# Retimed slot schedule for the PEER query passes, key scoring, sample top-k choices and the quadrant fold

A Trainium2 kernel in raw Bass, reviewed for correctness before it was run.

## The reference

~~~python
import jax, jax.numpy as jnp
from jax import lax
import numpy as np
D_MODEL = 1024
BATCH = 1
SEQ = 1024
DEPTH = 1
DEC_BATCH = 1
DEC_SEQ = 32
PAST_LEN = 1024
CHUNK = 64
D_MIX = D_MODEL
D_RET = D_MIX // 2
H_RET = 4
DK_RET = D_RET // H_RET
DV_RET = DK_RET
D_CONV = D_MIX - D_RET
CONV_W = 3
D_IN = 4 * D_RET + 3 * D_CONV
ROPE_THETA = 10000.0
RMS_EPS = 1e-6
PEER_HEADS = 8
N_KEYS = 128
N_EXPERTS = N_KEYS * N_KEYS
PEER_TOPK = 16
D_KEY = 256
D_KEY_HALF = D_KEY // 2
PEER_BLOCK = 256
kernel_name = "hybrid_retention_shortconv_peer_stream_step"
def rms_scale(x):
    xf = x.astype(jnp.float32)
    return xf * lax.rsqrt(jnp.mean(xf * xf, axis=-1, keepdims=True) + RMS_EPS)
def rmsnorm(x, g):
    return (rms_scale(x) * g.astype(jnp.float32)).astype(x.dtype)
def retention_log_decay():
    return np.log1p(-np.exp2(-5.0 - np.arange(H_RET))).astype(np.float32)
def rotary(x, pos):
    half = x.shape[-1] // 2
    inv = ROPE_THETA ** (-jnp.arange(half, dtype=jnp.float32) / half)
    ang = pos.astype(jnp.float32)[:, None] * inv[None, :]
    cos = jnp.cos(ang).astype(x.dtype)
    sin = jnp.sin(ang).astype(x.dtype)
    x1, x2 = x[..., :half], x[..., half:]
    return jnp.concatenate([x1 * cos - x2 * sin, x1 * sin + x2 * cos], axis=-1)
def retention_block(state, q, k, v):
    L = q.shape[2]
    lg = jnp.asarray(retention_log_decay())
    idx = jnp.arange(L, dtype=jnp.float32)
    dist = jnp.abs(idx[:, None] - idx[None, :])
    intra_decay = jnp.exp(lg[:, None, None] * dist).astype(q.dtype)
    q_decay = jnp.exp(lg[:, None] * (idx + 1.0)).astype(q.dtype)
    k_decay = jnp.exp(lg[:, None] * (L - 1.0 - idx)).astype(q.dtype)
    chunk_decay = jnp.exp(lg * L).astype(q.dtype)
    scores = jnp.einsum('bhid,bhjd->bhij', q, k) * intra_decay
    o = (jnp.einsum('bhij,bhje->bhie', scores, v)
         + jnp.einsum('bhid,bhde->bhie', q * q_decay[..., None], state))
    new_state = (chunk_decay[:, None, None] * state
                 + jnp.einsum('bhjd,bhje->bhde', k * k_decay[..., None], v))
    return o, new_state
def retention(state, q, k, v):
    B, H, L, _ = q.shape
    if L <= CHUNK:
        return retention_block(state, q, k, v)
    n = L // CHUNK
    def to_chunks(t):
        return jnp.moveaxis(t.reshape(B, H, n, CHUNK, t.shape[-1]), 2, 0)
    def step(s, qkv):
        o, s_new = retention_block(s, qkv[0], qkv[1], qkv[2])
        return s_new, o
    s_fin, o = lax.scan(step, state, (to_chunks(q), to_chunks(k), to_chunks(v)))
    o = jnp.moveaxis(o, 0, 2).reshape(B, H, L, v.shape[-1])
    return o, s_fin
def short_conv(buf, u, w):
    L = u.shape[1]
    ext = jnp.concatenate([buf.astype(u.dtype), u], axis=1)
    y = w[0] * ext[:, 0:L]
    for j in range(1, CONV_W):
        y = y + w[j] * ext[:, j:j + L]
    return y, ext[:, L:]
def peer(x, wq, keys1, keys2, u_tab, v_tab):
    shp = x.shape
    xt = x.reshape(-1, shp[-1])
    T = xt.shape[0]
    n_blk = -(-T // PEER_BLOCK)
    pad = n_blk * PEER_BLOCK - T
    xt = jnp.pad(xt, ((0, pad), (0, 0))).reshape(n_blk, PEER_BLOCK, shp[-1])
    def block(xb):
        q = (xb @ wq).reshape(PEER_BLOCK, PEER_HEADS, 2, D_KEY_HALF)
        s1 = jnp.einsum('thd,hnd->thn', q[:, :, 0], keys1)
        s2 = jnp.einsum('thd,hnd->thn', q[:, :, 1], keys2)
        v1, i1 = lax.top_k(s1, PEER_TOPK)
        v2, i2 = lax.top_k(s2, PEER_TOPK)
        cand = (v1[..., :, None] + v2[..., None, :]).reshape(PEER_BLOCK, PEER_HEADS, PEER_TOPK * PEER_TOPK)
        cidx = (i1[..., :, None] * N_KEYS + i2[..., None, :]).reshape(PEER_BLOCK, PEER_HEADS, PEER_TOPK * PEER_TOPK)
        top_s, sel = lax.top_k(cand, PEER_TOPK)
        eidx = jnp.take_along_axis(cidx, sel, axis=-1)
        gate = jax.nn.softmax(top_s.astype(jnp.float32), axis=-1).astype(xb.dtype)
        act = jax.nn.gelu(jnp.einsum('td,thkd->thk', xb, u_tab[eidx]))
        return jnp.einsum('thk,thkd->td', gate * act, v_tab[eidx])
    out = lax.map(block, xt)
    return out.reshape(-1, shp[-1])[:T].reshape(shp)
def layer(x, ret_state, conv_buf, pos0, g_mix, w_in, conv_w, w_out, g_ffn, wq, keys1, keys2, u_tab, v_tab):
    B, L, _ = x.shape
    h = rmsnorm(x, g_mix)
    proj = h @ w_in
    q, k, v, g, gb, gc, hc = jnp.split(
        proj, [D_RET, 2 * D_RET, 3 * D_RET, 4 * D_RET, 4 * D_RET + D_CONV, 4 * D_RET + 2 * D_CONV], axis=-1)
    def heads(t):
        return t.reshape(B, L, H_RET, -1).transpose(0, 2, 1, 3)
    pos = pos0 + jnp.arange(L, dtype=jnp.int32)
    q = rotary(heads(q), pos) * (DK_RET ** -0.5)
    k = rotary(heads(k), pos)
    o, ret_new = retention(ret_state, q, k, heads(v))
    o = rms_scale(o).astype(x.dtype)
    o = o.transpose(0, 2, 1, 3).reshape(B, L, D_RET) * jax.nn.silu(g)
    conv_y, conv_new = short_conv(conv_buf, gc * hc, conv_w)
    c = gb * conv_y
    x = x + jnp.concatenate([o, c], axis=-1) @ w_out
    x = x + peer(rmsnorm(x, g_ffn), wq, keys1, keys2, u_tab, v_tab)
    return x, ret_new, conv_new
def setup_inputs(seed: int = 0) -> dict:
    key = jax.random.key(seed)
    ks = jax.random.split(key, 16)
    nrm = jax.random.normal
    f32 = jnp.float32
    return {
        "x_prompt": nrm(ks[0], (BATCH, SEQ, D_MODEL), f32),
        "x_sample": nrm(ks[1], (DEC_BATCH, DEC_SEQ, D_MODEL), f32),
        "state_ret": nrm(ks[2], (DEPTH, DEC_BATCH, H_RET, DK_RET, DV_RET), f32),
        "state_conv": nrm(ks[3], (DEPTH, DEC_BATCH, CONV_W - 1, D_CONV), f32),
        "norm_mix_g": 1.0 + 0.02 * nrm(ks[4], (DEPTH, D_MODEL), f32),
        "w_in": nrm(ks[5], (DEPTH, D_MODEL, D_IN), f32) * D_MODEL ** -0.5,
        "conv_w": nrm(ks[6], (DEPTH, CONV_W, D_CONV), f32) * CONV_W ** -0.5,
        "w_out": nrm(ks[7], (DEPTH, D_MIX, D_MODEL), f32) * D_MIX ** -0.5,
        "norm_ffn_g": 1.0 + 0.02 * nrm(ks[8], (DEPTH, D_MODEL), f32),
        "peer_wq": nrm(ks[9], (DEPTH, D_MODEL, PEER_HEADS * D_KEY), f32) * D_MODEL ** -0.5,
        "peer_keys1": nrm(ks[10], (DEPTH, PEER_HEADS, N_KEYS, D_KEY_HALF), f32) * D_KEY_HALF ** -0.5,
        "peer_keys2": nrm(ks[11], (DEPTH, PEER_HEADS, N_KEYS, D_KEY_HALF), f32) * D_KEY_HALF ** -0.5,
        "peer_u": nrm(ks[12], (DEPTH, N_EXPERTS, D_MODEL), f32) * D_MODEL ** -0.5,
        "peer_v": nrm(ks[13], (DEPTH, N_EXPERTS, D_MODEL), f32) * PEER_HEADS ** -0.5,
        "norm_final_g": 1.0 + 0.02 * nrm(ks[14], (D_MODEL,), f32),
    }
def reference(x_prompt, x_sample, state_ret, state_conv, norm_mix_g, w_in, conv_w, w_out,
              norm_ffn_g, peer_wq, peer_keys1, peer_keys2, peer_u, peer_v, norm_final_g):
    yp, ys = x_prompt, x_sample
    bp = x_prompt.shape[0]
    rp_list, cp_list, rs_list, cs_list = [], [], [], []
    for l in range(DEPTH):
        w = (norm_mix_g[l], w_in[l], conv_w[l], w_out[l], norm_ffn_g[l],
             peer_wq[l], peer_keys1[l], peer_keys2[l], peer_u[l], peer_v[l])
        r0 = jnp.zeros((bp, H_RET, DK_RET, DV_RET), x_prompt.dtype)
        c0 = jnp.zeros((bp, CONV_W - 1, D_CONV), x_prompt.dtype)
        yp, rp, cp = layer(yp, r0, c0, 0, *w)
        ys, rs, cs = layer(ys, state_ret[l].astype(x_sample.dtype), state_conv[l], PAST_LEN, *w)
        rp_list.append(rp)
        cp_list.append(cp)
        rs_list.append(rs)
        cs_list.append(cs)
    y_prompt = rmsnorm(yp, norm_final_g)
    y_sample = rmsnorm(ys, norm_final_g)
    new_state_ret_prompt = jnp.stack(rp_list)
    new_state_conv_prompt = jnp.stack(cp_list)
    new_state_ret_sample = jnp.stack(rs_list)
    new_state_conv_sample = jnp.stack(cs_list)
    return (y_prompt, y_sample, new_state_ret_prompt, new_state_conv_prompt, new_state_ret_sample, new_state_conv_sample)
_drawn_inputs = setup_inputs
def setup_inputs(seed=0):
    import zlib
    import numpy as np
    out = dict(_drawn_inputs(seed))
    spreads = {}
    factors = {'norm_ffn_g': 2.89, 'norm_final_g': 2.874}
    for name, (base, spread) in spreads.items():
        noise = np.random.default_rng([zlib.crc32(name.encode()), seed]).standard_normal(out[name].shape)
        drawn = base * np.exp(spread * noise) if base else spread * noise
        out[name] = __import__('jax').numpy.asarray(drawn.astype(out[name].dtype))
    for name, factor in factors.items():
        out[name] = (out[name] * factor).astype(out[name].dtype)
    return out
~~~

## The kernel before

This version passed the check below.

Parts that the change does not touch are left out, as marked.

~~~python
from contextlib import ExitStack
import concourse.bass as bass
from concourse import mybir
F32 = mybir.dt.float32
I32 = mybir.dt.int32
U32 = mybir.dt.uint32
ALU = mybir.AluOpType
ACT = mybir.ActivationFunctionType
AX_X = mybir.AxisListType.X
P = 128
D = 1024
KC = D // P
SEQ = 1024
DEC = 32
TOK = SEQ + DEC
TILES = SEQ // P
SAMPLE = TILES
H = 4
RET = H * P
CH = (D - RET) // P
PH = 8
BLK = 2 * PH
NK = 128
TOPK = 16
STEPS = PH * TOPK
QUADS = P // DEC
TOTAL = TILES * STEPS + STEPS // QUADS
RING = 7
BUFFERS = 3
UNIT = 256
RET_UNITS = 4 * RET // UNIT
CONV_UNITS = 3 * CH
EPS = 1e-6
LOWEST = -3.0e38
GROUPS = [(0, 1), (2, 3), (4, 5), (6, 7, SAMPLE)]
ORDERS = [(0, 1), (2, 3), (4, 5), (SAMPLE, 6, 7)]
RANK = {t: r for r, t in enumerate(t for order in ORDERS for t in order)}
FIRST = -2 * STEPS
LAST = TOTAL + 16
USE_AT = [24, 64, 24, 24]
USE_EVERY = 4
MIX_EVERY = 22
QUADS_AT = 7 * STEPS + 40
def rows_of(t):
    return P if t < SAMPLE else DEC
def group_of(t):
    return min(t // 2, len(GROUPS) - 1)
def base_of(j):
    return 2 * STEPS * (j - 1)
def width(j):
    return sum(rows_of(t) for t in GROUPS[j])
def column(t):
    return P * (t - GROUPS[group_of(t)][0])
def place(t):
    return ORDERS[group_of(t)].index(t)
def first_use_at(j):
    return base_of(j) + USE_AT[j]
def conv_at(j):
    return first_use_at(j) + USE_EVERY * RET_UNITS * (1 if j == 0 else len(GROUPS[j]))
def mix_at(t):
    j = group_of(t)
    if t == 1:
        return 4
    return conv_at(j) + (24 if j in (1, 2) else 4) + MIX_EVERY * place(t)
def out_at(t):
    j = group_of(t)
    return max(mix_at(t) + 22, conv_at(j) + USE_EVERY * CONV_UNITS + 2 + 10 * place(t))
def x_turn_at(t):
    if t < 2:
        return first_use_at(0) - 4 + 16 * t
    return first_use_at(group_of(t)) - 10 + 4 * place(t)
def residual_stays(t):
    return t < 2 or t in (2, 4)
def waits_aside(t):
    return t in (3, 7)
def aside_until(t):
    return STEPS * (t - 2) + 2
TURNS = [(x_turn_at(t), t, "x") for t in RANK]
TURNS += [(out_at(0) + 10, 0, "first"), (mix_at(1) + 23, 0, "xn"), (out_at(1) + 13, 1, "xn")]
for j in range(1, len(GROUPS)):
    TURNS += [(out_at(ORDERS[j][-1]) + 12 + 3 * place(t), t, "xn") for t in ORDERS[j]]
TURNS.sort()
def x_turn(t):
    return [x[1:] for x in TURNS].index((t, "x"))
def last_turn_at(j):
    return max(x[0] for x in TURNS if group_of(x[1]) == j and x[2] == "xn")
PASSES = [(0, 0, (0,), -130, 4, 0), (0, 1, (0,), -106, 4, 0), (0, 2, (0,), 12, 3, 1), (0, 3, (0,), 22, 2, 1)]
PASSES += [(0, h, (0, 1), 43 + 14 * (h - 4), 3, 0) for h in range(4, PH)]
PASSES += [(0, h, (1,), 96 + 7 * h, 3, 0) for h in range(4)]
for j in range(1, len(GROUPS)):
    PASSES += [(j, h, GROUPS[j], last_turn_at(j) + 5 + 15 * h, 2, 0) for h in range(PH)]
SCORES = [(h, t) for _, h, tiles, *_ in PASSES for t in tiles]
CHOICES = [c for c in SCORES if c[1] != SAMPLE] + [c for c in SCORES if c[1] == SAMPLE]
def score(h, t):
    return SCORES.index((h, t))
def pick(h, t):
    return CHOICES.index((h, t))
def pass_of(h, t):
    return [n for n, p in enumerate(PASSES) if p[1] == h and t in p[2]][0]
def pass_end(n):
    return PASSES[n][3] + -(-2 * KC // PASSES[n][4])
def copy_at(n):
    return pass_end(n) + (PASSES[n][4] == 2)
def keys_at(h, t):
    n = pass_of(h, t)
    return copy_at(n) + 1 + (3 if t == SAMPLE else 7 * PASSES[n][2].index(t))
def scores_at(h, t):
    return keys_at(h, t) + (1 if PASSES[pass_of(h, t)][4] > 2 else 2)
def choose_at(h, t):
    if (h, t) == (1, 0):
        return 0
    return choose_at(PH - 1, t - 1) + 7 * (h + 1) if t == SAMPLE else scores_at(h, t) + 1
def passes_before(slot):
    return sum(p[3] < slot for p in PASSES)
def copies_before(slot):
    return sum(1 + (n == 0 or width(p[0]) > 2 * P) for n, p in enumerate(PASSES) if p[3] < slot)
def copied(n):
    return copies_before(PASSES[n][3] + 1)
def scores_before(slot):
    return sum(keys_at(h, t) < slot for h, t in SCORES)
def turns_before(slot):
    return sum(x[0] < slot for x in TURNS)
def uses_of(j):
    out = []
    for u in range(RET_UNITS):
        if j == 0:
            out.append(("ret", u, 0, first_use_at(0) + USE_EVERY * u))
            out.append(("ret", u, 1, [out_at(0) + 9, -118, -114, -110, 0, 1, 2, 3][u]))
            continue
        for i, t in enumerate(GROUPS[j]):
            out.append(("ret", u, t, first_use_at(j) + USE_EVERY * (u * len(GROUPS[j]) + i)))
    for v in range(CONV_UNITS):
        out.append(("ChB"[v % 3], v, None, conv_at(j) + USE_EVERY * v))
    return sorted(out, key=lambda x: x[3])
USES = [uses_of(j) for j in range(len(GROUPS))]
USES_BEFORE = [sum(len(u) for u in USES[:j]) for j in range(len(GROUPS) + 1)]
def use_at(j, kind, unit, t=None):
    return [x[:3] for x in USES[j]].index((kind, unit, t))
def bank_index(j, q):
    return q % 3 if j == 0 and USES[0][q][3] < 0 else 0
def bank_before(j, q):
    return max((p for p in range(q) if bank_index(j, p) == bank_index(j, q)), default=None)
def taken_at(slot):
    kinds = [x[0] in ("ret", "C") for x in USES[0] if x[3] < slot]
    return sum(kinds), len(kinds) - sum(kinds)
def taken(j, q):
    flat = [x[0] for u in USES[:j] for x in u] + [x[0] for x in USES[j][:q + 1]]
    by_act = flat[-1] in ("ret", "C")
    return "act" if by_act else "dve", sum((k in ("ret", "C")) == by_act for k in flat)
def taken_all(j):
    flat = [x[0] for u in USES[:j + 1] for x in u]
    by_act = sum(k in ("ret", "C") for k in flat)
    return by_act, len(flat) - by_act
STREAM = sorted(
    [(USES[j][use_at(j, "ret", u, GROUPS[j][0])][3], 0, "ret", j, u) for j in range(1, 4) for u in range(RET_UNITS)]
    + [(USES[j][use_at(j, "ChB"[2 * i % 3], 2 * i)][3], 0, "conv", j, i) for j in range(4) for i in range(CONV_UNITS // 2)]
    + [(USES[0][use_at(0, "ret", RING, t)][3], 0, "ret", 0, t) for t in GROUPS[0]]
    + [(p[3], 1, "wq", n, p[1]) for n, p in enumerate(PASSES)])
ITEM = {x[2:]: i for i, x in enumerate(STREAM)}
def batches_of(t):
    if t == 0:
        return [(h, h) for h in range(PH)]
    if t == 1:
        return [(0, 0), (1, 1), (2, 3), (4, 7)]
    if t in (2, 6):
        return [(0, 1), (2, 3), (4, 5), (6, 7)]
    if t == SAMPLE:
        return [(0, 7)]
    return [(0, 3), (4, 7)]
GATES = sorted(((t, first, last) for t in range(TILES + 1) for first, last in batches_of(t)),
               key=lambda b: pick(b[2], b[0]))
def gates_ready(t, h):
    return [n for n, b in enumerate(GATES) if b[0] == t and b[1] <= h <= b[2]][0] + 1
def layer_kernel(nc, xT, x, w_ret, w_conv, w_out, wq, keysT, uv, g_mix, g_ffn, g_fin, conv_par,
                 ret_state, cos_sin, decay_p, decay_s, edge_p, edge_s, block_decay, ident, sel, iota,
                 y, out_ret_p, out_ret_s, out_conv_p, out_conv_s):
    with ExitStack() as ctx:
        def sb(name, shape, dt=F32):
            return ctx.enter_context(nc.sbuf_tensor(name, shape, dt))
        def sem(name):
            return ctx.enter_context(nc.semaphore(name))
        wide = max(width(j) for j in range(len(GROUPS)))
        ring = sb("ring", [P, RING, 2 * D])
        w_out_sb = sb("w_out_sb", [P, KC, D])
        keys_sb = sb("keys_sb", [P, BLK, NK])
        stream = sb("stream", [P, BUFFERS, 2 * D])
        xn_in = sb("xn_in", [P, KC * wide])
        qkvg = sb("qkvg", [P, 2, 4 * RET])
        conv_out = sb("conv_out", [P, CH, wide])
        conv_tmp = sb("conv_tmp", [P, 2, wide + 4])
        turn = sb("turn", [P, KC * wide])
        qT = sb("qT", [P, 4 * P])
        scores = sb("scores", [P, 2, NK])
        pairs_left = sb("pairs_left", [P, 2, 2 * NK])
        top_v = sb("top_v", [P, 2, TOPK])
        top_i = sb("top_i", [P, 2, TOPK], U32)
        top_f = sb("top_f", [P, 2, TOPK])
        best_v = sb("best_v", [P, TOPK])
        best_i = sb("best_i", [P, TOPK], U32)
        half_i = sb("half_i", [P, TOPK, 2], U32)
        half_f = sb("half_f", [P, TOPK, 2])
        pick_f = sb("pick_f", [P, TOPK])
        idx = sb("idx", [P, 4, STEPS], I32)
        gate = sb("gate", [P, 4, STEPS])
        reduced = sb("reduced", [P, 2, PH])
        x1 = sb("x1", [P, 2, D])
        xn = sb("xn", [P, 3, D])
        dots = sb("dots", [P, RING])
        weights = sb("weights", [P, RING])
        g_ffn_sb = sb("g_ffn_sb", [P, D])
        g_fin_sb = sb("g_fin_sb", [P, D])
        ident_sb = sb("ident_sb", [P, P])
        iota_sb = sb("iota_sb", [P, TOPK])
        decay_p_sb = sb("decay_p_sb", [P, H, P])
        decay_s_sb = sb("decay_s_sb", [DEC, H, DEC])
        edge_p_sb = sb("edge_p_sb", [P, 2, H])
        edge_s_sb = sb("edge_s_sb", [DEC, 2, H])
        cs_sb = sb("cs_sb", [P, 2, P])
        state_p = sb("state_p", [P, H, P])
        state_s = sb("state_s", [P, H, P])
        eps_sb = sb("eps_sb", [P, 1])
        g_mix_sb = sb("g_mix_sb", [P, KC])
        par = sb("par", [P, CH, 5])
        new_tail = sb("new_tail", [P, CH, 2, 2])
        stat = sb("stat", [P, 10])
        rot = turn[:, 0:D].rearrange("p (g c) -> p g c", g=2 * H)
        swap = turn[:, D:2 * D].rearrange("p (g c) -> p g c", g=2 * H)
        qkT = swap
        ret_o = rot[:, 0:H, :]
        gate_c = conv_tmp[:, 0, :]
        conv_y = conv_tmp[:, 0, :]
        taps = conv_tmp[:, 1, :]
        pairs = pairs_left[:, 0, :].rearrange("p (i j) -> p i j", i=TOPK)
        left = pairs_left[:, 1, :]
        hot = pairs_left[:, :, :].rearrange("p a b -> p (a b)")
        sum_T = [xn[:, t % 3, :].rearrange("p (k t) -> p k t", k=KC) for t in range(TILES + 1)]
        folded_T = xn[:, 0, 0:KC * DEC].rearrange("p (k t) -> p k t", k=KC)
        def xn_of_group(j):
            return xn_in[:, 0:KC * width(j)].rearrange("p (k c) -> p k c", k=KC)
        def xnT_of_group(j):
            return turn[:, 0:KC * width(j)].rearrange("p (k c) -> p k c", k=KC)
        def qk_of(t):
            return qkvg[:, t % 2, 0:2 * RET] if t < SAMPLE else x1[:, 0, :]
        def vg_of(t):
            return qkvg[:, t % 2, 2 * RET:] if t < SAMPLE else xn[:, 0, :]
        def k_dec_of(t):
            return qk_of(t)[:, 0:RET].rearrange("p (h c) -> p h c", h=H)
        def decayed_of(t):
            return qk_of(t)[:, RET:].rearrange("p (h c) -> p h c", h=H)
        def gatedT_of(t):
            return vg_of(t)[:, RET:].rearrange("p (h c) -> p h c", h=H)
        def x1_of(t):
            return x1[:, t % 2, :] if t < SAMPLE else xn_in[:, 0:D]
        def xn_of(t):
            return xn[:, t % 3, :] if t < SAMPLE else xn_in[:, D:2 * D]
        def scores_of(t, h):
            if t < SAMPLE:
                return scores[:, :, :]
            return qkvg[:, 0, h * 2 * NK:(h + 1) * 2 * NK].rearrange("p (s k) -> p s k", s=2)
        def cs_of(t):
            return state_s[:, 0:2, :] if t == 1 else cs_sb[:, :, :]
        def x_hat_of(t):
            return qk_of(t)
        def x_of(t):
            if waits_aside(t):
                return conv_out[:, :, :].rearrange("p c n -> p (c n)")[:, 0:D]
            return x1[:, t % 2, :] if residual_stays(t) else qk_of(t)
        def residual_in(eng, t):
            if waits_aside(t):
                eng.wait_ge(x_moved, sum(waits_aside(i) for i in range(t + 1)))
            elif t == SAMPLE:
                eng.wait_ge(x_in[2], 16)
            else:
                eng.wait_ge(x_in[t % 2], 16 * sum(i % 2 == t % 2 and not waits_aside(i) for i in range(t + 1)))
        def state_of(t):
            return state_p if t < SAMPLE else state_s
        expert_sum = ctx.enter_context(nc.psum_tensor("expert_sum", [P, D], F32))
        x1_ps = ctx.enter_context(nc.psum_tensor("x1_ps", [P, D], F32))
        tp = ctx.enter_context(nc.psum_tensor("tp", [P, 2, 512], F32))
        mm = ctx.enter_context(nc.psum_tensor("mm", [P, 2, 512], F32))
        def bank_of(j, q):
            b = bank_index(j, q)
            return expert_sum[:, (b - 1) * 512:b * 512] if b else mm[:, 1, :]
        def pass_width(n):
            return sum(rows_of(t) for t in PASSES[n][2])
        def query_bank(n, s):
            w = pass_width(n)
            if n == 0 and s:
                return x1_ps[:, 0:w]
            return mm[:, PASSES[n][5], s * 2 * P:s * 2 * P + w] if w <= 2 * P else mm[:, s, 0:w]
        def queryT(n, s):
            w = pass_width(n)
            if w <= 2 * P:
                return qT[:, s * 2 * P:s * 2 * P + w]
            return conv_tmp[:, 0, 0:w] if s else qT[:, 0:w]
        def xnT_of_first():
            return qk_of(0).rearrange("p (k c) -> p k c", k=KC)
        def xnT_of_pass(n):
            j, h, tiles = PASSES[n][:3]
            if tiles == (0,):
                return xnT_of_first()
            at = column(tiles[0])
            return xnT_of_group(j)[:, :, at:at + pass_width(n)]
        consts_in, w_out_in, keys_in, par_in, g_mix_in = (sem("consts_in"), sem("w_out_in"), sem("keys_in"),
                                                          sem("par_in"), sem("g_mix_in"))
        ident_in, g_ffn_in, g_fin_in = sem("ident_in"), sem("g_ffn_in"), sem("g_fin_in")
        eps_set, root_table = sem("eps_set"), sem("root_table")
        state_set, warmed = sem("state_set"), sem("warmed")
        x1_half, first_squared, xn_half = sem("x1_half"), sem("first_squared"), sem("xn_half")
        first_keyed, first_read, chosen_first = sem("first_keyed"), sem("first_read"), sem("chosen_first")
        last_table = sem("last_table")
        x_ahead_in = [sem("x_ahead_in0"), sem("x_ahead_in1"), sem("x_ahead_in2")]
# ... lines 313 to 321 left out
        TAKEN = dict(act=act_took, dve=dve_took)
# ... lines 323 to 344 left out
        CONSTS = [
# ... lines 346 to 371 left out
        def tile_of(g):
            return g // STEPS, g % STEPS
        def end_of(t):
            return min((t + 1) * STEPS, TOTAL)
        def x1_before_back(t):
            return min(2 * ((t + 1) // 2 + 1), TILES + 1)
# ... lines 378 to 381 left out
        def _(sp):
# ... lines 383 to 394 left out
            def load_x_ahead(t):
                n, j = rows_of(t), group_of(t)
                yield first_use_at(j) - 22
                if residual_stays(t):
                    sp.wait_ge(sum_started, t - 1)
                    sp.dma_start(x1_of(t), x[t * P:(t + 1) * P, :]).then_inc(x_in[0], 16)
                    return
                sp.wait_ge(x1_ready, GROUPS[j][0])
                if t == SAMPLE:
                    sp.wait_ge(sum_started, 5)
                sp.dma_start(x_of(t)[0:n, :], x[t * P:t * P + n, :]).then_inc(x_ahead_in[2 if t == SAMPLE else t % 2], 16)
            def used(i):
# ... lines 407 to 409 left out
                if kind == "ret" and j == 0:
                    q = use_at(0, "ret", RING, n)
                    return USES[0][q][3] + 2, projected, q + 1
                q = use_at(j, "ret", n, GROUPS[j][-1]) if kind == "ret" else use_at(j, "ChB"[(2 * n + 1) % 3], 2 * n + 1)
                return USES[j][q][3] + 2, projected, USES_BEFORE[j] + q + 1
            def load_stream():
# ... lines 416 to 431 left out
            def load_consts():
# ... lines 433 to 437 left out
                sp.dma_start(g_fin_sb[:, :], g_fin).then_inc(g_fin_in, 16)
                yield base_of(1) + STEPS
                sp.wait_ge(rotated, 2)
                sp.dma_start(state_s[:, :, :], ret_state).then_inc(state_in, 16)
            def load_x(t):
# ... lines 443 to 453 left out
                else:
                    yield base_of(j) + (STEPS + 2 if t % 2 else 12)
                    sp.wait_ge(sum_started, t - 1)
                sp.dma_start(x1_of(t)[0:n, :], x[rows, :]).then_inc(x_in[2 if t == SAMPLE else t % 2], 16)
# ... lines 458 to 469 left out
            def store_states():
                j = len(GROUPS) - 1
                yield out_at(SAMPLE)
                sp.wait_ge(tails_ready, 2 * CH)
# ... lines 474 to 508 left out
        def _(act):
# ... lines 510 to 513 left out
            def norm(t):
                n, r = rows_of(t), RANK[t]
                yield x_turn_at(t) - 3
                x_loaded(act, t)
                wait(act, x1_ready, GROUPS[group_of(t)][0])
                if t == SAMPLE:
                    y_stored(act, 3)
# ... lines 521 to 529 left out
            def projection(j):
                for q, (kind, unit, t, slot) in enumerate(USES[j]):
# ... lines 532 to 542 left out
                    if unit in (0, 4):
                        wait(act, x1_ready, GROUPS[j][0])
                        if t == SAMPLE:
                            act.wait_ge(sum_started, 5)
# ... lines 547 to 620 left out
            def queries():
                for m, (j, h, tiles, *_) in enumerate(PASSES):
                    yield copy_at(m)
                    act.wait_ge(silu_done, sum(mix_at(t) < copy_at(m) for t in RANK))
                    w = pass_width(m)
                    if m == 0:
# ... lines 627 to 633 left out
                    if w <= 2 * P:
                        act.activation(qT[:, :].rearrange("p (s c) -> p s c", s=2)[:, :, 0:w],
                                       mm[:, PASSES[m][5], :].rearrange("p (s c) -> p s c", s=2)[:, :, 0:w],
                                       ACT.Copy).then_inc(query_copied, 1)
                    else:
                        for s in range(2):
                            act.activation(queryT(m, s), query_bank(m, s), ACT.Copy).then_inc(query_copied, 1)
            def score_copies():
                for c, (h, t) in enumerate(SCORES):
                    if c == 0:
                        continue
                    n = rows_of(t)
                    yield scores_at(h, t)
                    act.wait_ge(keyed, c)
                    if t < SAMPLE:
# ... lines 649 to 651 left out
            def exponentials():
                for t, first, last in GATES:
                    n = rows_of(t)
                    yield choose_at(last, t) + 6
                    act.wait_ge(exp_in, pick(last, t) + 1)
                    g = gate[0:n, t % 4, first * TOPK:(last + 1) * TOPK]
                    act.activation(g, g, ACT.Exp).then_inc(exp_done, 1)
            def quads():
                yield QUADS_AT
                y_stored(act, 5)
                act.wait_ge(xn_ready, RANK[SAMPLE] + 1)
# ... lines 663 to 717 left out
        def _(pe):
# ... lines 719 to 727 left out
            def projection(j):
                xnj = xn_of_group(j)
                w = width(j)
                for q, (kind, unit, t, slot) in enumerate(USES[j]):
# ... lines 732 to 736 left out
                    elif j:
                        by_act, by_dve = taken_all(j - 1)
                        pe.wait_ge(act_took, by_act)
                        pe.wait_ge(dve_took, by_dve)
                        pe.wait_ge(query_copied, copied(max(m for m, p in enumerate(PASSES) if p[5] == 1)))
                    bank = bank_of(j, q)
                    if kind == "ret":
                        if t == GROUPS[j][0] or j == 0:
                            weight = item_in("ret", j, unit, t).rearrange("p (k n) -> p k n", k=KC)
                        n, at = rows_of(t), column(t)
# ... lines 747 to 848 left out
            def queries():
                for m, (j, h, tiles, slot, pace, _) in enumerate(PASSES):
                    yield slot
                    pe.wait_ge(xnT_copied, 2 * turns_before(slot))
# ... lines 853 to 875 left out
            def scoring():
                for c, (h, t) in enumerate(SCORES):
# ... lines 878 to 890 left out
                    pe.wait_ge(ret_squared, max(retained) + 1)
                    at = column(t) - column(PASSES[m][2][0])
                    for s in range(2):
                        ins = pe.matmul(tp[0:n, c % 2, s * NK:(s + 1) * NK], queryT(m, s)[:, at:at + n],
# ... lines 895 to 947 left out
        def _(dve):
# ... lines 949 to 976 left out
            def conv(j):
                w, sample = width(j), SAMPLE in GROUPS[j]
                prompt = w - DEC * sample
                length = prompt + (2 + DEC) * sample
                pieces = [(0, prompt, 0), (prompt, w, 2)] if sample else [(0, w, 0)]
                for c in range(CH):
# ... lines 983 to 1001 left out
                    for i in range(3):
# ... lines 1003 to 1008 left out
                        settle()
                    last = j == len(GROUPS) - 1
                    ins = dve.tensor_copy(new_tail[:, c, 0, :], taps[:, prompt:prompt + 2])
                    if sample:
# ... lines 1013 to 1017 left out
                    if c == 0:
                        wait(dve, x_moved, sum(waits_aside(t) for t in range(GROUPS[j][-1] + 1)))
                    dve.wait_ge(projected, USES_BEFORE[j] + qb + 1)
                    for a, b, shift in pieces:
# ... lines 1022 to 1136 left out
            def first_choice():
                yield choose_at(0, 0)
                for s in range(2):
                    dve.wait_ge(first_keyed, s + 1)
# ... lines 1141 to 1182 left out
            def choices():
                for h, t in CHOICES[1:]:
                        n, c, at = rows_of(t), score(h, t), choose_at(h, t)
                        tv, ti, tf, bv, bi = top_v[0:n], top_i[0:n], top_f[0:n], best_v[0:n], best_i[0:n]
                        for s in range(2):
# ... lines 1188 to 1220 left out
            def gates():
                for b, (t, first, last) in enumerate(GATES):
                    n, heads = rows_of(t), last - first + 1
                    yield choose_at(last, t) + 8
                    dve.wait_ge(exp_done, b + 1)
                    g = gate[0:n, t % 4, first * TOPK:(last + 1) * TOPK].rearrange("p (h k) -> p h k", k=TOPK)
# ... lines 1227 to 1231 left out
            def quads():
                yield QUADS_AT
                steps = STEPS // QUADS
                dve.wait_ge(chosen, PH * (TILES + 1))
                dve.wait_ge(gate_ready, len(GATES))
                for q in range(QUADS):
# ... lines 1238 to 1277 left out
_OUTS = [("y", (TOK, D)), ("ret_p", (P, H, P)), ("ret_s", (P, H, P)), ("conv_p", (P, CH, 2)), ("conv_s", (P, CH, 2))]
def constants():
# ... lines 1280 to 1298 left out
    sel = np.tile(np.eye(DEC, dtype=f), (QUADS, 1))
    iota = np.tile(np.arange(TOPK, dtype=f), (P, 1))
    return dict(cos_sin=cos_sin, decay_p=dp, decay_s=ds, edge_p=ep, edge_s=es, ident=eye, sel=sel, iota=iota), (cp, cs)
def kernel(x_prompt, x_sample, state_ret, state_conv, norm_mix_g, w_in, conv_w, w_out, norm_ffn_g, peer_wq,
# ... lines 1303 to 1332 left out
    for name, v in data.items():
        v = np.ascontiguousarray(v)
        arrays[f"in_{name}"] = v
        aps[name] = nc.dram_tensor(f"in_{name}", v.shape, mybir.dt.from_np(v.dtype), kind="ExternalInput").ap()
    outs = [nc.dram_tensor(f"out_{n}", s, F32, kind="ExternalOutput").ap() for n, s in _OUTS]
# ... lines 1338 to 1348 left out
~~~

## The change

The change spreads the top-k work of the later token groups more evenly over the slot schedule. Query passes of groups 1 to 3 start every 16 slots instead of 15, and the second tile of a pass is scored 8 slots after the first, so the choices on VectorE fall at an even spacing of 8. The sample tile's eight choices are spaced 12 slots apart. The step that spreads the sample over four partition quadrants moves 60 slots later, so that it still follows the last choice and gate.

~~~diff
--- before.py
+++ after.py
@@ -39,9 +39,9 @@
 LAST = TOTAL + 16
 USE_AT = [24, 64, 24, 24]
 USE_EVERY = 4
 MIX_EVERY = 22
-QUADS_AT = 7 * STEPS + 40
+QUADS_AT = 7 * STEPS + 100
 def rows_of(t):
     return P if t < SAMPLE else DEC
 def group_of(t):
     return min(t // 2, len(GROUPS) - 1)
@@ -87,9 +87,9 @@
 PASSES = [(0, 0, (0,), -130, 4, 0), (0, 1, (0,), -106, 4, 0), (0, 2, (0,), 12, 3, 1), (0, 3, (0,), 22, 2, 1)]
 PASSES += [(0, h, (0, 1), 43 + 14 * (h - 4), 3, 0) for h in range(4, PH)]
 PASSES += [(0, h, (1,), 96 + 7 * h, 3, 0) for h in range(4)]
 for j in range(1, len(GROUPS)):
-    PASSES += [(j, h, GROUPS[j], last_turn_at(j) + 5 + 15 * h, 2, 0) for h in range(PH)]
+    PASSES += [(j, h, GROUPS[j], last_turn_at(j) + 5 + 16 * h, 2, 0) for h in range(PH)]
 SCORES = [(h, t) for _, h, tiles, *_ in PASSES for t in tiles]
 CHOICES = [c for c in SCORES if c[1] != SAMPLE] + [c for c in SCORES if c[1] == SAMPLE]
 def score(h, t):
     return SCORES.index((h, t))
@@ -102,15 +102,15 @@
 def copy_at(n):
     return pass_end(n) + (PASSES[n][4] == 2)
 def keys_at(h, t):
     n = pass_of(h, t)
-    return copy_at(n) + 1 + (3 if t == SAMPLE else 7 * PASSES[n][2].index(t))
+    return copy_at(n) + 1 + (3 if t == SAMPLE else (8 if PASSES[n][0] else 7) * PASSES[n][2].index(t))
 def scores_at(h, t):
     return keys_at(h, t) + (1 if PASSES[pass_of(h, t)][4] > 2 else 2)
 def choose_at(h, t):
     if (h, t) == (1, 0):
         return 0
-    return choose_at(PH - 1, t - 1) + 7 * (h + 1) if t == SAMPLE else scores_at(h, t) + 1
+    return choose_at(PH - 1, t - 1) + 12 * (h + 1) if t == SAMPLE else scores_at(h, t) + 1
 def passes_before(slot):
     return sum(p[3] < slot for p in PASSES)
 def copies_before(slot):
     return sum(1 + (n == 0 or width(p[0]) > 2 * P) for n, p in enumerate(PASSES) if p[3] < slot)
~~~

## The check

The check is the build for the chip, then a run in the instruction-level simulator with its race detector on. The run must end, and the outputs must be finite and agree with the reference within bounds. The ways it can end:

A. it passes
B. a data race: two accesses to the same memory (SBUF, PSUM or DRAM) that nothing orders, a PSUM bank conflict among them
C. a semaphore race: a wait that different increments can meet, or an increment or clear that is not ordered with a wait and can change what the wait sees
D. deadlock or hang: instructions wait on each other for ever, whether the build finds the cycle, the simulator stops, or the run times out
E. NaN or inf turns up in an output or on the way
F. wrong values: finite, but they differ from the reference by more than the check allows
G. a read of memory that was never written or still holds another tile's data, or an access out of bounds
H. the build refuses the kernel: no space, an operand or instruction that the hardware rules do not allow, or a check of the builder such as low-precision accumulation
I. the chip stops the program with an error

## The review, before the run

All helpers derive order from slot numbers, so the new numbers must be put back into each of them.

**New times.** `last_turn_at` is 211, 427 and 720 for groups 1 to 3.
- Passes start at 216+16h, 432+16h and 725+16h.
- The first tile is keyed at slot+10, the second at slot+18 and chosen at slot+21.
- The sample is chosen at 858+12(h+1), last at 954.

**Gates against expert steps: safe.**
- Tile 2 chooses at 229+16h. Its pairs are gated at 253, 285, 317 and 349, against steps 256, 288, 320 and 352.
- That slack of 3 already exists in the passing version: tile 0, head 2 is gated at 29 for step 32.
- Tile 6 has slack 6; the other tiles have more.

**Sample and quads: safe.** The last sample gate is at 962 and `QUADS_AT` is now 996. Sample steps start at 1024, and a ring of 7 leaves room. `idx` and `gate` slot 0 (8 % 4) last served tile 4, whose steps end at 640. The scores in `qkvg[:, 0, …]` live longer, but no visible later writer touches them.

**Stream buffers: safe.** Passes of group 1 now tie with group 2 units at 280, 296, 312 and 328. `STREAM` breaks such ties with its 0/1 field. With three buffers, each load's predecessor ends before the load is needed: for example `wq` at 296 needs the pass at 280 finished, near 288. Even a swap of neighbours would not deadlock.

**`turn`, `qT`, `mm`: safe.**
- Group 1 passes end by 336, before rotation at `mix_at(4)` = 368. Group 2 passes end by 552, before `mix_at(SAMPLE)` = 636.
- Passes of groups 1 and 2 stay in `mm` bank 0, projections in bank 1.
- The second tile's key falls at the next pass's slot+2, as before, ahead of that pass's copy into `qT`.

**`scores`: safe.** The single buffer is refilled one slot before each choice, and choices are now 8 apart instead of 7 or 8.

**`tp`: the doubtful place.** Scoring writes `tp[0:n, c % 2, …]`. The turns also have to transpose through this PSUM tensor: a turn makes eight 128-column blocks, which fill both banks. The two are ordered by counts:
- `scores_before(slot)` uses `keys_at(h, t) < slot`.
- `turns_before(slot)` uses `x[0] < slot`.

Both are strict. If a key and a turn share a slot, neither count includes the other, whichever TensorE issues first.

The old schedule has no such tie. Around the x turns at 270 and 274 its keys are 263, 271 and 278. Around 526, 530 and 534 they are 524, 532 and 539. Group 0 and group 3 have none either.

The new schedule has two:
- Head 3, tile 2: pass 264, key 274; the x turn of tile 5 is at 274.
- Head 5, tile 5: pass 512, key 530; the x turn of tile 6 is at 530.

If scoring is issued first, the turn may overwrite a bank whose scores ScalarE copies only at `scores_at` (276 or 532). If the turn is issued first, the key matmul may write a bank whose transposes are still being copied out. The wait on `query_copied` does not help: that copy is at slot 273 or 521 and says nothing of the turn. `ret_squared` covers retention only. The Trainium skill's "PSUM — Partial Sum Buffer" page says that a TensorE write overlapping another engine's access in the same bank and quadrant is an error, not a stall.

The waits inside the turn and scoring generators are not shown. An inclusive count on the right side, such as `turns_before(keys_at(h, t) + 1)` with turns issued first, would close this. The visible query wait, `2 * turns_before(slot)`, is strict, so the least trust goes to these two ties.

**Numerics, shapes, dtypes:** no operand changes.

Chances: A 37, B 47, C 3, D 6, E 1, F 3, G 1, H 2, I 0.

Forecast: B

## The result

The version failed with a data race.

~~~text
PsumBankConflict: PSUM bank conflict (core 0): DVE READ(tp) and the earlier PE WRITE(tp) both use PSUM bank 4, partitions 0-31, and nothing orders them: the earlier instruction is PE instruction #3248 and engine DVE is only synchronized with PE instructions through #3246. Two engines may not access one 2048-byte PSUM bank within the same 32-partition quadrant at the same time, reads included and whether or not their bytes overlap (here partitions 0-127 on PE and 0-127 on DVE): the bank is one single-ported RAM per partition and the hardware does not arbitrate. On trn2 the NEFF runs to completion and NRT reports TRAINIUM_NC_ERROR_TYPE_PSUM_COLLISION (NRT_EXEC_COMPLETED_WITH_ERR, code 1004), a colliding read can return corrupted data and a colliding Activation or DVE write is mostly dropped; measured for every pairing of a PE write, an Activation read or write and a DVE read or write in one block, clean across quadrants and across banks. Order the two with a semaphore wait, or put them on different banks. (neuron-cc's scheduler fences such pairs, in a pass concourse does not run; Tile serializes the accesses to each PSUM bank.)
Prior Instruction I-15947 :  PE Matmult out=[dt.float32@tp_set+128:[[1024, 128], [1, 128]]] in=[dt.float32@keys_sb_set+896:[[2048, 128], [1, 128]], dt.float32@qT_set+256:[[512, 128], [1, 128]]] start_tensor_calc=True stop_tensor_calc=True tile_size=(128, 128) tile_position=(0, 0)  update:S[keyed]++1
Current Instruction I-26936 : DVE TensorTensor wait:S[xnT_ready]>=21 out=[dt.float32@xn_in_set+128:[[2304, 128], [256, 4], [1, 128]]] in=[dt.float32@tp_set:[[1024, 128], [1, 512]], dt.float32@g_mix_sb_set:[[8, 128], [1, 4], [0, 128]]] op=AluOpType.mult  update:S[xnT_copied]++1
~~~

## The repair

A later version passed the same check. Against the failing version:

~~~diff
--- before.py
+++ after.py
@@ -62,19 +62,20 @@
     if t == 1:
         return 4
     return conv_at(j) + (24 if j in (1, 2) else 4) + MIX_EVERY * place(t)
 def out_at(t):
     j = group_of(t)
     return max(mix_at(t) + 22, conv_at(j) + USE_EVERY * CONV_UNITS + 2 + 10 * place(t))
 def x_turn_at(t):
     if t < 2:
         return first_use_at(0) - 4 + 16 * t
-    return first_use_at(group_of(t)) - 10 + 4 * place(t)
+    j = group_of(t)
+    return first_use_at(j) + [(-10, -6), (-10, -6), (-10, -3), (-10, -4, 0)][j][place(t)]
 def residual_stays(t):
     return t < 2 or t in (2, 4)
 def waits_aside(t):
     return t in (3, 7)
 def aside_until(t):
     return STEPS * (t - 2) + 2
 TURNS = [(x_turn_at(t), t, "x") for t in RANK]
 TURNS += [(out_at(0) + 10, 0, "first"), (mix_at(1) + 23, 0, "xn"), (out_at(1) + 13, 1, "xn")]
 for j in range(1, len(GROUPS)):
~~~

## Why

**Where it collides.** The tool names two accesses to PSUM bank 4, the first bank of `tp` after the two banks each of `expert_sum` and `x1_ps`.

*The earlier access is a key-scoring matmul.*
- It writes `tp` at +128, which is `c % 2` = 0 and `s` = 1.
- It reads `qT` at +256, which is `s` = 1 with `at` = 0, so it scores the first tile of a pass.
- It reads block 7 of `keys_sb` (896 / 128), which fits head 3, half 1, if the blocks lie as 2h + s.
- The first tile of pass (1, 3) is tile 2. `SCORES` holds 16 entries for group 0 and six for heads 0 to 2 of group 1, so its `c` is 22. That is even, hence bank 0.

*The later access is VectorE copying half a turn out of `tp`.*
- It scales by `g_mix_sb` into `xn_in` at column 128 of a 256-wide group, so this is an x turn of an odd tile.
- It waits for `xnT_ready` >= 21 and raises `xnT_copied`.
- `TURNS` sorts to -236, -220, -140, 27, 39, 54, 58, 208, 211, 270, 274 and so on. At two halves per turn, count 21 is the first half of turn index 10: the x turn of tile 5 at 274.

**Why nothing orders them.** With `last_turn_at(j) + 5 + 16 * h`, the pass of head 3 starts at 211 + 5 + 48 = 264. It ends at 272, is copied at 273 and is keyed at 274. That is the very slot of the turn. With `15 * h` the key fell at 271.

`turns_before` counts `x[0] < slot`, so `turns_before(274)` is 10, so a wait built on it asks for only 20 copies. The copy in the message is the 21st.

VectorE is synchronized through PE #3246 and the key is #3248, so TensorE issued the key after the transposes that the wait stands for. The key may therefore write the bank before or while the transposes are read.

The `8 if PASSES[n][0] else 7` spacing plays no part in this tie, because tile 2 is first in its pass. `QUADS_AT` and `12 * (h + 1)` play no part either.

**The repair.** It leaves the new spacing and moves the x turns through a table of offsets.
- The group 2 entry `(-10, -3)` puts tile 5 at 277. The neighbouring keys are then 274 and 282, so the strict counts include whichever came earlier. This is the line that removes the reported conflict.
- The group 3 entry `(-10, -4, 0)` moves tile 6 from 530 to 532. That clears a second tie, with head 5, tile 5: pass 512, first key 522, second key 530. This tie needs both `16 * h` and the spacing of 8. Tile 7 goes from 534 to 536, which removes no tie but keeps it four slots after tile 6.
- The group 0 and group 1 entries change nothing. Tiles 0 and 1 return earlier, and `(-10, -6)` equals the old formula.

This is a real cure for this schedule, since the accesses become ordered. The strict comparisons remain, so another retiming can bring a tie back.

**Not settled.** The waits inside the scoring and turn generators are left out above. That the key waits on a strict turn count is inferred from the helpers, from the visible `2 * turns_before(slot)` in `queries`, and from a repair that only moves slots. Whether the tie at 530 would fail alone is not run.

## On a chip

Yes, it can do harm: the Trainium skill's "PSUM — Partial Sum Buffer" page says that a TensorE write overlapping a VectorE read in one bank and quadrant is not arbitrated, ends the run with status 1004 and can return wrong data. By the code, if the key lands before the copy it also overwrites transposed columns meant for `xn_in` of tile 5, so values go wrong even without an overlap in time. That rests on the page and the code; no chip run is shown.

## The review in hindsight

The review was right, and the deciding step was to put the new slot numbers back into both strict counts: "If a key and a turn share a slot, neither count includes the other". It then listed the ties and named "Head 3, tile 2: pass 264, key 274; the x turn of tile 5 is at 274", which is the pair in the tool's message. Checking that the old schedule had no such tie separated the change from the version that passed.

It left open which of the two TensorE issues first. The message answers for the half it names: the transposes of the turn's first half come first, the case it described as "the key matmul may write a bank whose transposes are still being copied out". Its second tie, at 530, was not reported by the run, but the repair moves that turn too. Its proposed fix, an inclusive count on the key's side, was not run and may not fit the order seen. Between #3246 and #3248 there is room only for the key's other matmul, so the turn's second half seems to be issued after the key. A key that waited for the copies of both halves could then deadlock. No flaw in the deciding argument.

## What to carry to other kernels

When semaphore wait values are computed from a slot table with strict comparisons, two users of one PSUM bank that land in the same slot can leave one of them waiting for too little. After any retiming, list the slots of every user of each shared bank and look for equal numbers across the lists, not only within the list that was edited. Here, raising a spacing from 15 to 16 moved one key from 271 to 274, onto a turn that had not been touched.
